# A change to a kernel

A Trainium2 kernel in raw Bass. Each change is traced through the code before it is run; then its result is given, and at the end why.

## The inputs

From the reference program:

~~~python
D_MODEL = 1024
BATCH = 1
SEQ = 512
DEPTH = 1
CTX_LEN = 256
GRID_W = 64
EPS = 1e-6
N_ATTN_HEADS = 8
ATTN_DH = 64
ATTN_DV = 2 * ATTN_DH
ATTN_QK_DIM = N_ATTN_HEADS * 2 * ATTN_DH
ATTN_V_DIM = N_ATTN_HEADS * ATTN_DV
ATTN_SCALE = ATTN_DH ** -0.5
ATTN_QBLOCK = 128
ROPE_THETA = 10000.0
ROPE_AXIS_DIM = ATTN_DH // 2
D_SSD = D_MODEL
SSD_HEADDIM = 64
SSD_HEADS = D_SSD // SSD_HEADDIM
SSD_GROUPS = 4
SSD_HPG = SSD_HEADS // SSD_GROUPS
SSD_STATE = 128
SSD_CONV_W = 3
SSD_CHUNK = 64
XBC_DIM = D_SSD + 2 * SSD_GROUPS * SSD_STATE
IN_SPLITS = (ATTN_QK_DIM, 2 * ATTN_QK_DIM, 2 * ATTN_QK_DIM + ATTN_V_DIM, 2 * ATTN_QK_DIM + ATTN_V_DIM + D_SSD, 2 * ATTN_QK_DIM + ATTN_V_DIM + D_SSD + XBC_DIM, 2 * ATTN_QK_DIM + ATTN_V_DIM + D_SSD + XBC_DIM + 2 * SSD_HEADS)
IN_COLS = IN_SPLITS[-1] + 2 * D_MODEL
N_EXPERTS = 64
EXPERT_FF = 256
SHARED_FF = 256
TOP_K = 8
N_EXPERT_GROUPS = 8
TOPK_GROUPS = 4
ROUTED_SCALE = 2.5
MOE_BLOCK = 128
DEPTH_2 = 2
HEAD_DIM = 64
def setup_inputs(seed=0):
    out = dict(first_inputs(seed))
    for name, value in second_inputs(seed + 1).items():
        if name != "x":
            out[name + "_2"] = value
    return out
def setup_inputs(seed=0):
    import zlib
    import numpy as np
    out = dict(_drawn_inputs(seed))
    spreads = {}
    factors = {'lam_k2': 2.92, 'd_skip': 2.817, 'conv_b_2': 4.95}
    for name, (base, spread) in spreads.items():
        noise = np.random.default_rng([zlib.crc32(name.encode()), seed]).standard_normal(out[name].shape)
        drawn = base * np.exp(spread * noise) if base else spread * noise
        out[name] = jnp.asarray(drawn.astype(out[name].dtype))
    for name, factor in factors.items():
        out[name] = (out[name] * factor).astype(out[name].dtype)
    return out
~~~

## The kernel

This version passes the check below. Parts that the changes do not touch are left out, as marked.

~~~python
import itertools
import numpy as np
import concourse.bass as bass
from concourse import mybir
from contextlib import ExitStack
F32 = mybir.dt.float32
ACT = mybir.ActivationFunctionType
ALU = mybir.AluOpType
AX = mybir.AxisListType.X
P = 128
D = 1024
KD = D // P
SEQ = 512
NT = SEQ // P
CTX = 256
NC = CTX // P
EPS = 1e-6
GW = 512
SLOTS = 2
F32R = mybir.dt.float32r
RAW_SLOTS, PART = 4, 2048
# ... lines 22 to 27 stand in the diff
        self.sem, self.n = sem, 0
    def __call__(self, eng, ins):
        self.n += 1
        ins.then_inc(self.sem, 1)
        eng.wait_ge(self.sem, self.n)
class Ring:
# ... lines 34 to 39 left out
class Chip:
    def __init__(self, nc, ctx, t):
# ... lines 42 to 45 left out
        self.ps = ctx.enter_context(nc.psum_tensor("banks", [P, 8, GW], F32))
# ... lines 47 to 56 left out
        self.ring = Ring(self.sb(ctx, "weights", [P, SLOTS, KD * GW]),
                         [self.sem(f"weights_landed{i}") for i in range(SLOTS)], self.sem("weights_used"))
        self.gate = self.sb(ctx, "gate_rows", [P, 2, D])
        self.split = SplitRing(self)
# ... lines 61 to 66 left out
    def sb(self, ctx, name, shape, dt=F32, lined=True):
        if lined and shape[0] == P and int(np.prod(shape[1:])) >= 2 * P:
            self.line_up(ctx)
        self.uid += 1
        start = (self.nc.sbuf_base + 31) // 32 * 32
        tensor = ctx.enter_context(self.nc.sbuf_tensor(f"{name}_{self.uid}", shape, dt))
        self.placed[id(tensor)] = (tensor, name, start, shape)
        return tensor
    def rounded(self, tensor):
        _, name, start, shape = self.placed[id(tensor)]
        self.uid += 1
        return self.nc.alloc_sbuf_tensor_at(f"{name}_r_{self.uid}", shape, F32R, offset=start)
    def over(self, tensor, name, shape, dt, skip=0):
# ... lines 80 to 84 left out
    def sem(self, name):
        self.uid += 1
        s = self.nc.alloc_semaphore(f"{name}_{self.uid}")
        self.sems.append(s)
        return s
# ... lines 90 to 104 left out
        for at, k, w, src in parts:
# ... lines 106 to 136 left out
        self.kept, self.settled, self.lent = None, False, None
# ... lines 138 to 150 left out
        self.lent = self.highs % 2
# ... lines 152 to 187 left out
    def high(self, c, act):
        if self.high_made:
            self.high_made = False
            return
        n = self.highs
        self.highs += 1
        act.wait_ge(self.landed[n % RAW_SLOTS], self.fill[n])
        if n in self.borrowed:
            act.wait_ge(self.used, self.borrowed[n][1])
        elif n - 2 in self.borrowed:
            act.wait_ge(self.used, n - 3)
        elif n >= 2:
            act.wait_ge(self.used, n - 1)
        z = self.sizes[n]
        c.nc.scalar.activation(self.pair(n)[0][:, 0:z], self.raw[n % RAW_SLOTS][:, 0:z], ACT.Copy).then_inc(self.high_ready, 1)
# ... lines 203 to 210 left out
        high, low = self.pair(n)
# ... lines 212 to 221 left out
def split_stage(c, pairs):
    nc = c.nc
    with ExitStack() as s:
        rounded = c.sem("values_rounded")
        block = s.enter_context(nc.Block())
        @block.scalar
        def _(act):
            for high, _, values in pairs:
                nc.scalar.activation(high, values, ACT.Copy).then_inc(rounded, 1)
        @block.vector
        def _(dve):
            for n, (high, low, values) in enumerate(pairs):
                dve.wait_ge(rounded, n + 1)
# ... lines 235 to 241 left out
        c.split.owed = 0
    c.nc.tensor.matmul(out, lhs[0], rhs[1], start=False, stop=False)
    return c.nc.tensor.matmul(out, lhs[1], rhs[0], start=False, stop=stop)
def warm(c, bank, n):
    for _ in range(n):
        c.nc.tensor.matmul(c.ps[:, bank, 0:P], c.ident[:], c.ident[:], start=True, stop=True)
# ... lines 248 to 264 left out
        at = (2 * k + v) * P
# ... lines 266 to 314 left out
DH = 64
# ... lines 316 to 318 left out
def dilated_attention(c, triples, pair, tiles):
    nc = c.nc
    J = len(triples)
    with ExitStack() as s:
# ... lines 323 to 382 left out
        def _(act):
            for i in range(J + 4):
                if i < J:
                    act.wait_ge(biased, i + 1)
                    nc.scalar.activation(pr[:, i % 3], pr[:, i % 3], ACT.Exp, bias=nm[:, i % 3:i % 3 + 1],
                                         scale=DH ** -0.5, accum_out=total[:, i % 3:i % 3 + 1]).then_inc(expd, 1)
# ... lines 389 to 427 left out
def project_heads(c, jobs, src, ahead=None, given=None, spare=(), scratch=None, pool_work=None, beside=None, tables=None, late=None, first=None, begun=None, opened=None):
    nc = c.nc
    ready = len(begun.pairs) if begun else 0
# ... lines 431 to 434 left out
    with ExitStack() as s:
# ... lines 436 to 510 left out
        def _(act):
# ... lines 512 to 515 left out
            for i, (job, w) in enumerate(works):
# ... lines 517 to 521 left out
                if w["rope"]:
                    if r >= 2:
                        act.wait_ge(roped, r - 1)
                    nc.scalar.activation(raw[:, r % 2, 0:n], bank, ACT.Copy, scale=w.get("scale", 1.0)).then_inc(rawed, 1)
                    r += 1
                else:
                    if w.get("shape"):
                        bank = w["shape"](bank)
                    nc.scalar.activation(w["out"], bank, ACT.Copy, scale=w.get("scale", 1.0)).then_inc(left, 1)
# ... lines 531 to 533 left out
        def _(dve):
# ... lines 535 to 552 left out
            for i, (job, w) in enumerate(works):
# ... lines 554 to 557 left out
                if w["rope"]:
# ... lines 559 to 562 left out
                    nc.vector.scalar_tensor_tensor(raw_low[:, 0:n], c.ps[0:w["m"], i % 4, 0:n], w.get("scale", 1.0), raw[:, r % 2, 0:n].bitcast(F32), ALU.mult, ALU.subtract).then_inc(lowed, 1)
# ... lines 564 to 571 left out
class Rows:
    def __init__(self, c, s, rs, mean=None):
        self.rs = rs
        self.mean = c.sb(s, "mean_square", [P, NT]) if mean is None else mean
        self.squared, self.lifted = c.sem("rows_squared"), c.sem("rows_lifted")
        self.rooted = c.sem("rows_rooted")
    def square(self, c, act, t, junk):
        c.nc.scalar.activation(junk, c.x[:, t], ACT.Square, scale=1.0 / 32, accum_out=self.mean[:, t:t + 1]).then_inc(self.squared, 1)
    def root(self, c, pool, t):
        at = slice(t, t + 1)
# ... lines 582 to 584 left out
        c.nc.gpsimd.tensor_tensor(self.rs[:, at], self.mean[:, at], c.half[:, 0:1], ALU.pow).then_inc(self.rooted, 1)
class Turn:
    def __init__(self, c, row, xg, rs, rooted, banks, high, low):
        self.row, self.xg, self.rs, self.rooted, self.banks, self.high, self.low = row, xg, rs, rooted, banks, high, low
        self.weighted, self.turned = c.sem("turn_weighted"), c.sem("turn_turned")
        self.highs, self.lows = c.sem("turn_high"), c.sem("turn_low")
    def weigh(self, c, dve, t):
        if t >= 2:
            dve.wait_ge(self.turned, 2 * (t - 1))
        if self.rooted:
            dve.wait_ge(self.rooted, t + 1)
        c.nc.vector.scalar_tensor_tensor(self.xg[:, t % 2], c.x[:, t], self.rs[:, t:t + 1], self.row, ALU.mult, ALU.mult).then_inc(self.weighted, 1)
    def turn(self, c, pe, t, settle=False):
        pe.wait_ge(self.weighted, t + 1)
# ... lines 599 to 614 left out
class Residual:
    def __init__(self, c, s, gain, ft):
        self.gain, self.ft = gain, ft
        self.mean = c.sb(s, "branch_mean", [P, NT])
        self.rs = c.sb(s, "branch_rstd", [P, NT])
        self.done, self.squared, self.lifted = c.sem("res_done"), c.sem("res_squared"), c.sem("res_lifted")
        self.rooted, self.fed, self.added = c.sem("res_rooted"), c.sem("res_fed"), c.sem("res_added")
# ... lines 622 to 632 left out
    def root(self, c, pool, t):
        at = slice(t, t + 1)
# ... lines 635 to 637 left out
        c.nc.gpsimd.tensor_tensor(self.rs[:, at], self.mean[:, at], c.half[:, 0:1], ALU.pow).then_inc(self.rooted, 1)
    def add(self, c, dve, t):
        dve.wait_ge(self.rooted, t + 1)
# ... lines 641 to 647 left out
        self.c, self.res, self.rows, self.turn = c, res, rows, turn
    def act(self, act):
        c, res, rows, turn = self.c, self.res, self.rows, self.turn
# ... lines 651 to 667 left out
        c, res, rows = self.c, self.res, self.rows
# ... lines 669 to 709 left out
        c, res, rows, turn = self.c, self.res, self.rows, self.turn
# ... lines 711 to 726 left out
        c, res, rows = self.c, self.res, self.rows
# ... lines 728 to 762 left out
class TurnPlain(Turn):
    def weigh(self, c, dve, t):
        if t >= 2:
            dve.wait_ge(self.turned, 2 * (t - 1))
        dve.wait_ge(self.rooted, t + 1)
# ... lines 768 to 770 left out
    def out_v(self, c, dve, t):
        dve.wait_ge(self.turned, 2 * t + 1)
        for k in range(4):
            to, frm = self.block(c, k, t)
            c.nc.vector.tensor_scalar(to, frm, c.scale2[:, k:k + 1], c.shift2[:, k:k + 1], ALU.mult, ALU.add)
    def out_a(self, c, act, t):
        act.wait_ge(self.turned, 2 * t + 2)
        for k in range(4, KD):
            to, frm = self.block(c, k, t)
# ... lines 780 to 782 left out
        c, res, rows, turn = self.c, self.res, self.rows, self.turn
# ... lines 784 to 812 left out
def final_product(c, pe, res, place, n):
    weights = []
# ... lines 815 to 818 left out
        high, low = weights[hf]
# ... lines 820 to 829 left out
def project_norm(c, w, groups, lhs, gain, scratch, rows_of, ahead, begun, rows_late=None):
# ... lines 831 to 833 left out
        rows, turn = rows_of(s, scratch[1])
# ... lines 835 to 872 left out
def ffn(c, l, big, src, gain, next_rows, ahead, early, store, opened, following):
    nc, t = c.nc, c.t
    w_up, w_down = t["w_up_2"][l], t["w_down_2"][l]
    with ExitStack() as s:
        gT = big.rearrange("p (k n) -> p k n", n=SEQ)
        ready = len(opened.pairs)
# ... lines 879 to 883 left out
        conv, bias = columns[:, 0:3], columns[:, 3]
# ... lines 885 to 904 left out
        own, first, second = (own_high, own_low), (src[0][:, 0:4], src[0][:, 4:8]), (src[1][:, 0:4], src[1][:, 4:8])
# ... lines 906 to 957 left out
        def _(act):
# ... lines 959 to 967 left out
            for f in range(KF + 1):
# ... lines 969 to 972 left out
                if f < KF:
                    for v in range(2):
# ... lines 975 to 978 left out
                        nc.scalar.activation(a[:, f % 2, v], c.ps[:, 2 * (f % 4) + v], ACT.Identity, scale=conv[:, 2, ch:ch + 1],
                                             bias=bias[:, ch:ch + 1]).then_inc(begun, 1)
# ... lines 981 to 1069 left out
class ForgetBeside:
# ... lines 1071 to 1076 left out
        self.ready, self.summed, self.parted = c.sem("forget_ready"), c.sem("forget_summed"), c.sem("forget_parted")
    def sp(self, sp):
# ... lines 1079 to 1082 left out
        sp.dma_start(self.bf[:], t["b_f_2"].unsqueeze(0).to_broadcast([P, B_HEADS])).then_inc(self.landed, 16)
        sp.dma_start(fx.pick[:], t["pick"]).then_inc(self.landed, 16)
    def pe(self, pe, i, left):
# ... lines 1086 to 1091 left out
        if i == 5:
            pe.wait_ge(self.ready, 5)
# ... lines 1094 to 1098 left out
    def act(self, act, i):
        c, fx = self.c, self.fx
        if i == 3:
            act.wait_ge(self.ready, 1)
            c.nc.scalar.activation(fx.e, fx.e, ACT.Exp, scale=-1.0).then_inc(self.ready, 1)
            act.wait_ge(self.ready, 2)
            c.nc.scalar.activation(fx.e, fx.e, ACT.Ln, bias=1.0).then_inc(self.ready, 1)
# ... lines 1106 to 1108 left out
    def dve(self, dve, i, left):
        c, fx, lf = self.c, self.fx, self.lf
        if i == 2:
# ... lines 1112 to 1116 left out
            c.nc.vector.scalar_tensor_tensor(fx.e, fx.z, -1.0, fx.z, ALU.mult, ALU.max).then_inc(self.ready, 1)
        if i == 4:
            dve.wait_ge(self.ready, 3)
            for n in (0, 2):
                c.nc.vector.scalar_tensor_tensor(lf[:, :, n * B_HEADS:(n + 1) * B_HEADS], fx.z, 0.0, fx.e, ALU.min, ALU.subtract).then_inc(self.ready, 1)
# ... lines 1122 to 1147 left out
        at = c.split.highs % 2
# ... lines 1149 to 1163 left out
def fox(c, t, room):
    nc = c.nc
    U = KD * NT
# ... lines 1167 to 1169 left out
    own = slice(0, DH), slice(DH, P)
# ... lines 1171 to 1281 left out
def block2(c, out, y_dram, acc):
    nc, t = c.nc, c.t
    gains = t["norm_gains_2"]
    def row(sp, dst, src, landed):
        sp.dma_start(dst, src.to_broadcast([P, D])).then_inc(landed, 16)
# ... lines 1287 to 1290 left out
    with ExitStack() as s2:
        kept = [c.over(acc, f"weight_part{i}", [P, PART], F32R, i * PART) for i in range(2)]
        kept += [c.sb(s2, f"weight_part{i}", [P, PART], F32R) for i in range(2, 4)]
        c.split.kept = kept if c.split.highs % 2 else kept[2:4] + kept[0:2]
        rows = c.sb(s2, "norm_rows", [P, 2, D])
# ... lines 1296 to 1298 left out
        rs, mean = c.shift2[:, 0:NT], c.scale2[:, 0:NT]
# ... lines 1300 to 1316 left out
        with ExitStack() as s:
            plain = c.sb(s, "oT_parts", [P, 2, KA, SEQ])
            rounded = c.rounded(plain)
# ... lines 1320 to 1322 left out
            with ExitStack() as sa:
# ... lines 1324 to 1354 left out
                for cc in range(4):
                    own = slice(cc * P, (cc + 1) * P)
# ... lines 1357 to 1437 left out
        c.split.kept = None
# ... lines 1439 to 1486 left out
SSD_H, SSD_G, SSD_P = 16, 4, 64
TC = NC + NT
# ... lines 1489 to 1530 left out
def front(c, h, hc, low, lowc, lam, cond, subln, ssd_gain, yT, xt, btok, bT, cT, taps, bias, loads, conv_first):
    nc, t = c.nc, c.t
    flat = lambda a: a[:].rearrange("p a b -> p (a b)")
    with ExitStack() as s:
# ... lines 1535 to 1549 left out
        rs = spare[:, 1648:1648 + TC]
# ... lines 1551 to 1556 left out
        silud = c.sem("cond_silu")
        halved = c.sem("half_set")
        summed, lifted, rooted = c.sem("fr_summed"), c.sem("fr_lifted"), c.sem("fr_rooted")
        scaled, turned = c.sem("fr_scaled"), c.sem("fr_turned")
        taken_v, taken_a = c.sem("fr_taken_v"), c.sem("fr_taken_a")
        done, rowed, columned, ready = c.sem("ada_done"), c.sem("ada_rows"), c.sem("ada_columns"), c.sem("ada_ready")
# ... lines 1563 to 1569 left out
        def place(i, z):
            to, tile = dst[i]
            return to[:, 4 * z:4 * z + 4, tile * P:(tile + 1) * P]
        @block.sync
        def _(sp):
# ... lines 1575 to 1587 left out
            sp.dma_start(lv, t["lambdas"].unsqueeze(0).to_broadcast([P, 4, 64])).then_inc(lambda_in, 16)
# ... lines 1589 to 1593 left out
        def _(pe):
# ... lines 1595 to 1611 left out
            def columns_of(i):
                pe.wait_ge(rowed, i + 1)
                if i >= 2:
                    pe.wait_ge(ready, i - 1)
# ... lines 1616 to 1618 left out
            pe.wait_ge(silud, 1)
# ... lines 1620 to 1636 left out
        def _(act):
            def square(i):
                if i:
                    act.wait_ge(summed, i)
                nc.scalar.activation(sq, src[i], ACT.Square, scale=1.0 / 32, accum_out=ss[:, i:i + 1]).then_inc(summed, 1)
# ... lines 1642 to 1644 left out
            def high(k):
                m = mcol[k // 4][:, :, k % 4]
                nc.scalar.activation(h[0][:, k], low[:, k], ACT.Identity, scale=m[:, 0, 0:1], bias=m[:, 1, 0:1]).then_inc(highs, 1)
                nc.scalar.activation(hc[0][:, k], lowc[:, k], ACT.Identity, scale=m[:, 0, 1:2], bias=m[:, 1, 1:2]).then_inc(highs, 1)
            act.wait_ge(columns_in, 16)
            nc.scalar.activation(cond[:], columns[:, COND:COND + 16].rearrange("p (k w) -> p k w", w=2), ACT.Silu).then_inc(silud, 1)
# ... lines 1651 to 1662 left out
            act.wait_ge(ready, 2)
# ... lines 1664 to 1668 left out
            act.wait_ge(ready, 4)
# ... lines 1670 to 1672 left out
        def _(pool):
            for n, (a, z) in enumerate(((0, 2), (2, NT), (NT, TC))):
# ... lines 1675 to 1678 left out
                nc.gpsimd.tensor_tensor(rs[:, a:z], ss[:, a:z], c.half[:, 0:z - a], ALU.pow).then_inc(rooted, 1)
        @block.vector
        def _(dve):
            L = lambda ins: c.vlink(dve, ins)
            def scale(i):
                dve.wait_ge(rooted, 1 + (i >= 2) + (i >= NT))
                if i >= 2:
                    dve.wait_ge(turned, 2 * i - 2)
                nc.vector.tensor_scalar(xs[:, i % 2], src[i], rs[:, i:i + 1], None, ALU.mult).then_inc(scaled, 1)
# ... lines 1688 to 1695 left out
            def column(i):
                kind, half = 1 - i % 2, i // 2
                m = mcol[half][:, i % 2]
                at = ADA_B + 8 * kind + 4 * half
                dve.wait_ge(columned, i + 1)
                b = columns[:, at:at + 4].unsqueeze(2).to_broadcast([P, 4, 2])
                ps = c.ps[:, 2 + i % 2, 0:8].rearrange("p (k w) -> p k w", w=2)
                if kind:
                    g = columns[:, PRE_MIX + 4 * half:PRE_MIX + 4 * half + 4].unsqueeze(2).to_broadcast([P, 4, 2])
                    L(nc.vector.tensor_tensor(m, ps, b, ALU.add))
                    nc.vector.scalar_tensor_tensor(m, m, 1.0, g, ALU.add, ALU.mult).then_inc(ready, 1)
                else:
                    nc.vector.tensor_tensor(m, ps, b, ALU.add).then_inc(ready, 1)
# ... lines 1709 to 1749 left out
            dve.wait_ge(ready, 2)
# ... lines 1751 to 1762 left out
            dve.wait_ge(ready, 4)
# ... lines 1764 to 1768 left out
def ssd(c, s0, w_in, h, hc, xt, yT, drow, first):
    nc, t = c.nc, c.t
    HG = SSD_H // SSD_G
    GP = HG * SSD_P
    bT = c.sb(s0, "B_T", [P, SSD_G, CTX + SEQ])
# ... lines 1774 to 1783 left out
    column = lambda n: plan_of_rows[:, P + n:P + n + 1]
    IS_LOW, MOVES, STAYS, OWN, ONE = 0, 1, 5, 9, 11
# ... lines 1786 to 1789 left out
    def z_step(pe, g, tile, k):
        if g not in z_weights:
            z_weights[g] = [a.rearrange("p (k n) -> p k n", n=GP) for a in c.split.take(pe)]
        at = (g * NT + tile) * GP
        return mm3(c, early_z[:, at:at + GP], [a[:, k, tile * P:(tile + 1) * P] for a in h], [a[:, k] for a in z_weights[g]], k == 0, k == KD - 1)
    with ExitStack() as s:
        btok = c.sb(s, "B_tokens", [P, TC, SSD_G * P], lined=False)
        with ExitStack() as b:
            taps = c.sb(b, "taps", [P, 3, 16])
            bias = c.sb(b, "conv_bias", [P, 16])
            arow = c.sb(b, "a_row", [P, 2 * SSD_H])
            dbias = c.sb(b, "dt_bias", [P, 2 * SSD_H])
            spare = c.rounded(hs[1])
            c.split.kept = [spare[:, n] for n in range(NT)]
            def loads(sp, landed):
                sp.dma_start(arow[:], t["a_log"].rearrange("a d h -> a (d h)").to_broadcast([P, 2 * SSD_H])).then_inc(landed, 16)
                sp.dma_start(dbias[:], t["dt_bias"].rearrange("a d h -> a (d h)").to_broadcast([P, 2 * SSD_H])).then_inc(landed, 16)
                sp.dma_start(tri[:], t["tri"].rearrange("a p n -> p a n")).then_inc(landed, 16)
                sp.dma_start(drow[:], t["d_skip"].to_broadcast([P, SSD_H])).then_inc(landed, 16)
                sp.dma_start(plan_of_rows[:], t["exponent"]).then_inc(landed, 16)
                return 5
            first(btok, bT, cT, taps, bias, loads, conv_tiles(w_in))
            conv_project(c, w_in, h, hc, xt, bT, cT, btok, taps, bias, yT[:].rearrange("p k n -> p (k n)"))
            xparts = c.rounded(c.x)[:].rearrange("p t d -> p (t d)")
            exponents = xparts[:, PART:2 * PART].rearrange("p (t h n) -> p t h n", t=NT, h=HG)
            building_r = xparts[:, PART:PART + SEQ]
            building = building_r.bitcast(F32)
            sums = bT[0:96, :, 0:P]
# ... lines 1818 to 1823 stand in the diff
                c.split.buffers(c, bb)
                first_z = c.split.highs + 1
                in_place = [c.rounded(c.ring.buf)[:].rearrange("p s n -> p (s n)")[:, n * PART:(n + 1) * PART] for n in range(RAW_SLOTS)]
                high_rooms = [xparts[:, 0:PART], c.rounded(c.gate)[:].rearrange("p t d -> p (t d)")]
                for n in range(SSD_G):
                    at = first_z + n
# ... lines 1830 to 1841 left out
                def _(pe):
                    w = c.split.take(pe)
                    for bank, parts, n in ((3, hc, CTX), (2, h, SEQ)):
                        for k in range(KD):
                            last = mm3(c, c.ps[0:2 * SSD_H, bank, 0:n], [a[:, k * 32:(k + 1) * 32] for a in w], [a[:, k] for a in parts], k == 0, k == KD - 1)
# ... lines 1847 to 1870 left out
                def _(act):
# ... lines 1872 to 1875 left out
                    for n, (bank, a, z1) in enumerate(((3, 0, CTX), (2, CTX, CTX + SEQ))):
                        act.wait_ge(across, n + 1)
                        nc.scalar.activation(raw[:, a:z1], c.ps[0:2 * SSD_H, bank, 0:z1 - a], ACT.Copy).then_inc(rawed, 1)
                    act.wait_ge(step, 2)
                    nc.scalar.activation(dt[:], dt[:], ACT.Exp, scale=-1.0).then_inc(step, 1)
                    act.wait_ge(step, 3)
                    nc.scalar.activation(dt[:], dt[:], ACT.Ln, bias=1.0).then_inc(step, 1)
# ... lines 1883 to 1890 left out
                def _(dve):
# ... lines 1892 to 1902 left out
                    nc.vector.tensor_tensor(da[:], dt[:], arow[:].unsqueeze(1).to_broadcast([P, TC, 32]), ALU.mult).then_inc(step, 1)
                    nc.vector.tensor_scalar(z[:], dt[:], TINY, None, ALU.max).then_inc(step, 1)
        c.split.kept = None
        units = [(tile, g) for pair in ((0, 2), (1, 3)) for tile in range(NT) for g in pair]
        heads4 = lambda a: a.rearrange("p (h q) -> p h q", q=SSD_P)
        def rows_of(i):
            tile, g = units[i]
            return xt[:, tile + NC, g * GP:(g + 1) * GP]
        with ExitStack() as b:
            wt = [ex[:, :, n:n + 16] for n in (16, 48)]
            xw = c.sb(b, "x_weighted", [P, 2, D], lined=False)
            weighted = [c.sem(f"st_weighted{i}") for i in range(2)]
            outer = c.sem("st_outer")
            wt_ready = c.sem("st_weights")
            kept = c.sem("st_kept")
            termed, rounded, split = c.sem("st_terms"), c.sem("st_terms_rounded"), c.sem("st_terms_split")
            z_half = c.sem("st_z_half")
            block = b.enter_context(nc.Block())
            plan = []
            for n in range(5):
                plan.append((0, n, max(n - 1, 0), max(n - 2, 0) if n else None))
                plan.append((1, (1, 0, 5, 4, 3)[n], (3, 3, 2, 1, 0)[n], (None, 3, 3, 2, 1)[n]))
            def weighs(i):
                d, ch, _, _ = plan[i]
                return xw[:, i % 2], xt[:, ch], wt[d][:, ch]
            @block.scalar
            def _(act):
# ... lines 1930 to 1967 stand in the diff
                        nc.gpsimd.tensor_copy(masks[:, ONES], c.ident[:])
            @block.tensor
            def _(pe):
                nc.tensor.matmul(c.ps[:, 7], pick, sums, start=True, stop=True).then_inc(termed, 1)
                left = z_steps[DT_Z + KD:]
                for i, (d, ch, _, _) in enumerate(plan):
                    if i:
                        for g, tile, k in left[ST_Z * (i - 1):ST_Z * i]:
                            if (g, tile, k) == (1, 2, 0):
                                pe.wait_ge(split, 1)
# ... lines 1978 to 1984 stand in the diff
                        last = nc.tensor.matmul(c.ps[:, 2 * (i % 2) + g // 2, (g % 2) * GP:(g % 2 + 1) * GP],
# ... lines 1986 to 1991 stand in the diff
                for d in range(2):
                    nc.vector.tensor_tensor(wt[d], dt[:, :, 16 * d:16 * d + 16], wt[d], ALU.mult).then_inc(wt_ready, 1)
                for i, (d, ch, to, frm) in enumerate(plan):
                    if i >= 2:
                        dve.wait_ge(kept, i - 1)
                    new = hs[d][:, to]
                    psum = c.ps[:, 2 * (i % 2):2 * (i % 2) + 2].rearrange("p b n -> p (b n)")
                    if frm is None:
                        dve.wait_ge(outer, i + 1)
                        nc.vector.tensor_copy(new, psum).then_inc(kept, 1)
                    else:
                        L(nc.vector.tensor_tensor(new.rearrange("p (h q) -> p h q", q=SSD_P), hs[d][:, frm].rearrange("p (h q) -> p h q", q=SSD_P),
# ... lines 2004 to 2022 stand in the diff
        skipped = c.sem("so_skip")
        mixed = c.sem("so_mixed")
        diag = c.sem("so_diagonal")
        ready = c.sem("so_ready")
        z_done = c.sem("so_z")
        silud = c.sem("so_silu")
        gated = c.sem("so_gated")
        squared = c.sem("so_squared")
        lifted = c.sem("so_lifted")
        rooted = c.sem("so_rooted")
        block = s.enter_context(nc.Block())
        U = len(units)
        late = [g >= 2 for _, g in units]
# ... lines 2036 to 2042 stand in the diff
                    if i >= 2:
                        pool.wait_ge(ready, i - 1)
                    nc.gpsimd.tensor_tensor(heads4(skip[i % 2]), heads4(rows_of(i)), drow[:, HG * g:HG * (g + 1)].unsqueeze(2).to_broadcast([P, HG, SSD_P]),
                                            ALU.mult).then_inc(skipped, 1)
                j = i - 2
                if j < 0:
                    continue
                at = slice(j, j + 1)
                pool.wait_ge(squared, j + 1)
# ... lines 2052 to 2057 stand in the diff
                if i < U:
# ... lines 2059 to 2079 stand in the diff
                    last.then_inc(done, 1)
                if i:
                    j = i - 1
                    b = 4 * (j % 2)
                    pe.wait_ge(mixed, j + 1)
                    for hd in range(HG):
                        last = nc.tensor.matmul(c.ps[:, b, GP + hd * SSD_P:GP + (hd + 1) * SSD_P], E[:, j % 3, 0, hd],
                                                rows_of(j)[:, hd * SSD_P:(hd + 1) * SSD_P], start=True, stop=True)
                    last.then_inc(diag, 1)
                if i < U and late[i]:
                    if tile == 0:
                        w = [a.rearrange("p (k n) -> p k n", n=GP) for a in c.split.take(pe)]
                    pe.wait_ge(expd, i + 1)
                    for k in range(KD):
                        last = mm3(c, c.ps[:, 4 * (i % 2) + 1, 0:GP], [a[:, k, tok] for a in h], [a[:, k] for a in w], k == 0, k == KD - 1)
                    last.then_inc(z_done, 1)
            pe.wait_ge(ready, U - 1)
            warm(c, 3, 14)
        @block.scalar
        def _(act):
            def square(j):
                act.wait_ge(gated, j + 1)
# ... lines 2102 to 2111 stand in the diff
                act.wait_ge(decayed, i + 1)
                nc.scalar.activation(E[:, i % 3].rearrange("p d h n -> p (d h n)"), c.ps[:, b + 1:b + 3].rearrange("p b n -> p (b n)"), ACT.Exp).then_inc(expd, 1)
                if i >= 2:
                    square(i - 2)
                if i == 4:
                    c.split.high(c, act)
                if late[i]:
                    n = lates(i)
                    act.wait_ge(z_done, n + 1)
                    nc.scalar.activation(sz[n % 2], c.ps[:, b + 1, 0:GP], ACT.Silu).then_inc(silud, 1)
            square(U - 2)
            square(U - 1)
# ... lines 2124 to 2132 stand in the diff
                if i:
                    tile, g = units[j]
                    ch = tile + NC
                    dve.wait_ge(done, j + 1)
                    if j:
                        dve.wait_ge(ready, j)
                    for d in range(2):
                        last = nc.vector.tensor_tensor(heads4(off[:, d * GP:(d + 1) * GP]), heads4(c.ps[:, 4 * (j % 2) + 3, d * GP:(d + 1) * GP]),
                                                       ex[:, ch, 32 * d + HG * g:32 * d + HG * (g + 1)].unsqueeze(2).to_broadcast([P, HG, SSD_P]), ALU.mult)
                    L(last)
# ... lines 2143 to 2158 stand in the diff
                        gate = sz[lates(j) % 2]
                    else:
                        at = (g * NT + tile) * GP
                        gate = z_kept[:, at:at + GP]
# ... lines 2163 to 2170 stand in the diff
        g, d, side, part, hd = r // 32, r // 16 % 2, r // 8 % 2, r // 4 % 2, r % 4
        sign = 1.0 if (d == 0) == (side == 0) else -1.0
        sel[32 * d + 16 * d + 4 * g + hd, r] = sign
        if side:
            sel[64 + 16 * d + 4 * g + hd, r] = 1.0
        sel[r, P] = -float(part)
        for other in range(4):
            sel[r, P + 1 + other] = float(side == 0 and hd == other)
            sel[r, P + 5 + other] = float(side == 1 and hd == other)
# ... lines 2180 to 2183 left out
def z_tiles(w_in):
    GP = D // SSD_G
    return [[(KD, GP, cols(w_in, Z0 + g * GP, GP))] for g in range(SSD_G)]
def conv_tiles(w_in):
    return [[(KD, P, cols(w_in, XBC0 + n * P, P))] for n in range(16)]
def dt_tiles(w_in):
    return [[(KD, 2 * SSD_H, cols(w_in, DT0, 2 * SSD_H))]]
def conv_project(c, w_in, h, hc, xt, bT, cT, btok, taps, bias, scratch):
    nc = c.nc
    N = 16
    ALL = CTX + SEQ
    parts = lambda i: ((0, CTX), (CTX, ALL)) if i < 12 else ((CTX, ALL),)
    with ExitStack() as s:
# ... lines 2197 to 2202 left out
        silud = c.sem("cp_silu")
# ... lines 2204 to 2216 left out
        def _(pe):
            for i in range(N + 1):
# ... lines 2219 to 2226 left out
                if i and i - 1 < 12:
                    j = i - 1
                    pe.wait_ge(silud, j + 1)
# ... lines 2230 to 2240 left out
        def _(act):
            c.split.high(c, act)
            for i in range(N + 2):
                if i + 1 < N:
                    c.split.high(c, act)
                if i < N:
                    act.wait_ge(done, i + 1)
                    if i >= 2:
                        act.wait_ge(silud, i - 1)
# ... lines 2250 to 2256 left out
                    nc.scalar.activation(feature(i), ua[:, i % 2, a:], ACT.Silu).then_inc(silud, 1)
# ... lines 2258 to 2346 left out
def diff_units(c, hh, qT, qp, kh, kl, v, o_low, o_parts, lam, gcol, scratch, following, opened):
# ... lines 2348 to 2350 left out
    U = len(units)
    halves_of = slice(0, 64), slice(64, P)
    with ExitStack() as s:
# ... lines 2354 to 2374 left out
        lifted, rooted, scaled = c.sem("du_lifted"), c.sem("du_rooted"), c.sem("du_scaled")
# ... lines 2376 to 2389 left out
        def _(pool):
            def root(j):
# ... lines 2392 to 2396 left out
                nc.gpsimd.tensor_tensor(ss[:, at], ss[:, at], c.half[:, 0:1], ALU.pow).then_inc(rooted, 1)
# ... lines 2398 to 2400 left out
            def parts(i):
# ... lines 2402 to 2404 left out
                if i >= 6:
                    pool.wait_ge(rooted, i - 5)
# ... lines 2407 to 2481 left out
        def _(act):
            def take_out(m):
                act.wait_ge(out_turned, m + 1)
                nc.scalar.activation(place(o_low, m), c.ps[:, 7, 3 * P:4 * P], ACT.Copy, scale=gcol[:]).then_inc(out_full, 1)
# ... lines 2486 to 2488 left out
            for i in range(1, U + 6):
# ... lines 2490 to 2504 left out
                if 0 <= j < U:
# ... lines 2506 to 2510 left out
                    nc.scalar.activation(ob[:, j % 3], c.ps[:, 7, 2 * P:3 * P], ACT.Copy, scale=rl[:, j % 4, 0:1]).then_inc(boxed, 1)
                if j >= 3:
                    take_out(j - 3)
                if 0 <= j < U:
                    act.wait_ge(boxed, j + 1)
                    nc.scalar.activation(sq, ob[:, j % 3], ACT.Square, scale=P ** -0.5, accum_out=ss[:, j:j + 1]).then_inc(squared, 1)
# ... lines 2517 to 2521 left out
        def _(dve):
            L = lambda ins: c.vlink(dve, ins)
            for i in range(1, U + 5):
                e, k, m = i - 1, i - 2, i - 5
                if m >= 0:
                    dve.wait_ge(rooted, m + 1)
# ... lines 2528 to 2547 left out
def merge(c, w_in, h, yT, o_parts, cond, early, opened):
    nc, t = c.nc, c.t
    with ExitStack() as s:
        mT = c.sb(s, "mergedT", [P, KD, SEQ])
        x_back = c.sem("x_back")
        with ExitStack() as b:
# ... lines 2554 to 2561 left out
            rs = c.sb(b, "rstd", [P, NT])
# ... lines 2563 to 2568 left out
            gates = c.sem("mg_gates")
# ... lines 2570 to 2575 left out
            STEPS = 4 * KD
# ... lines 2577 to 2588 left out
            def _(pool):
                for j in range(STEPS):
                    if j == 2:
                        for i, kind in enumerate((2, 5)):
                            nc.gpsimd.dma_start(c.gate[:, i], t["b_ada"][:, kind * D:(kind + 1) * D].to_broadcast([P, D])).then_inc(bias_in, 16)
# ... lines 2594 to 2597 left out
                for i, name in enumerate(("g_post_mix", "g_post_ffn")):
                    nc.gpsimd.dma_start(stage[i], t[name].to_broadcast([P, D])).then_inc(post_in, 16)
# ... lines 2600 to 2603 left out
            def _(pe):
# ... lines 2605 to 2614 left out
                for i in range(KD):
                    b0 = 4 * (i % 2)
                    for pair in range(2):
# ... lines 2618 to 2637 left out
                        last.then_inc(gates if pair == 0 else done, 1)
# ... lines 2639 to 2652 left out
            def _(act):
# ... lines 2654 to 2657 left out
                for i in range(KD):
# ... lines 2659 to 2661 left out
                    act.wait_ge(gates, i + 1)
# ... lines 2663 to 2677 left out
            def _(dve):
# ... lines 2679 to 2710 left out
                plan = iter(range(STEPS))
# ... lines 2712 to 2750 left out
EXPERTS, TOP_K, GROUPS, TOP_GROUPS, EF = 64, 8, 8, 4, 256
# ... lines 2752 to 2754 left out
TABLE = MOST_BLOCKS + 8
# ... lines 2756 to 2765 left out
def experts(c, s, h_dram, table, y_dram, acc, early):
# ... lines 2767 to 2775 left out
    lent = c.sb(s, "lent", [P, 5632])
# ... lines 2777 to 2796 left out
    bias, small, iota = carve([E]), carve([64 + 8]), carve([TABLE])
# ... lines 2798 to 2804 left out
    at = used[0]
# ... lines 2806 to 2830 left out
        for v, (w, sem) in enumerate(((gate_w, gate_in), (up_w, up_in))):
# ... lines 2832 to 2834 left out
    def ahead(sp):
        for i, m in enumerate((0, 3, 4)):
            sp.dma_start(tri[:, i], t["tri"][m]).then_inc(landed, 16)
        sp.dma_start(bias, t["router_bias"].to_broadcast([P, E])).then_inc(landed, 16)
        sp.dma_start(pay, t["payload"]).then_inc(landed, 16)
        sp.dma_start(small, t["rank"].to_broadcast([P, 72])).then_inc(landed, 16)
        sp.dma_start(iota, t["blocks"].to_broadcast([P, TABLE])).then_inc(landed, 16)
# ... lines 2842 to 2851 left out
    tab = c.sb(s, "block_rows", [P, N, 4], I32)
# ... lines 2853 to 2861 left out
    kept, logits_turned, ranked = c.sem("ro_logits_kept"), c.sem("ro_logits_turned"), c.sem("ro_ranked")
# ... lines 2863 to 2865 left out
    sh_up, sh_silud, sh_gated, sh_down, evicted = (c.sem(f"sh_{n}") for n in ("up", "silu", "gated", "down", "evicted"))
# ... lines 2867 to 2871 left out
    up_done, silud, gated = c.sem("up_done"), c.sem("silued"), c.sem("gated")
# ... lines 2873 to 2879 left out
    with ExitStack() as sb:
# ... lines 2881 to 2885 left out
        def _(sp):
# ... lines 2887 to 2899 left out
            def weights(p, b):
# ... lines 2901 to 3290 left out
        def _(dve):
# ... lines 3292 to 3311 left out
            for tile in range(NT):
                other = gs[:, tile].unsqueeze(1).to_broadcast([P, GROUPS, GROUPS])
                own = gs[:, tile].unsqueeze(2).to_broadcast([P, GROUPS, GROUPS])
# ... lines 3315 to 3434 left out
def combine_norm(c, y_dram, acc, turn, rows, load_row, ahead, room):
    nc = c.nc
    HALF = TOP_K // 2
    with ExitStack() as s:
# ... lines 3439 to 3441 left out
        rs = c.sb(s, "ffn_rstd", [P, NT])
# ... lines 3443 to 3445 left out
        squared, lifted, rooted = c.sem("co_squared"), c.sem("co_lifted"), c.sem("co_rooted")
# ... lines 3447 to 3622 left out
~~~

## The check

Each version is built for the chip and then run in the instruction-level simulator with its race detector on. The run must end, and the outputs must be finite and agree with the reference within bounds. A version can fail by a data race, a semaphore race, a deadlock, NaN or inf, wrong values, a read of memory that it has not written, or a refusal by the build. The simulator fills memory that was never written with NaN and refuses most reads of bytes that still belong to an earlier tile.

## Change 1, to the kernel above

~~~diff
--- before.py
+++ after.py
@@ -22,6 +22,7 @@
 LINE = 256
 EXPONENT_COLUMNS = P + 16
 DT_Z, ST_Z = 16, 6
+POOL_HEADS = 10
 TINY = 1.2e-38
 class Link:
     def __init__(self, sem):
@@ -1818,6 +1819,7 @@
             terms_r = c.rounded(bT)[:, :, P:2 * P]
             terms = terms_r.bitcast(F32)
             masks = c.rounded(tri)
+            own = c.rounded(bT)[:, :, 0:2 * P]
             with ExitStack() as bb:
                 z = c.sb(bb, "z", [P, TC, 2 * SSD_H])
                 raw = c.sb(bb, "dt_raw", [2 * SSD_H, CTX + SEQ])
@@ -1930,38 +1932,44 @@
                 def silu(n):
                     nc.scalar.activation(z_kept[:, n * GW:(n + 1) * GW], c.ps[:, 4 + n], ACT.Silu)
                 act.wait_ge(wt_ready, 2)
-                for i in range(1, len(plan), 2):
+                for i in range(len(plan)):
                     if i >= 2:
                         act.wait_ge(outer, i - 1)
                     to, rows, weights = weighs(i)
-                    for hd in range(SSD_H):
+                    for hd in range(POOL_HEADS, SSD_H):
                         at = slice(hd * SSD_P, (hd + 1) * SSD_P)
                         last = nc.scalar.activation(to[:, at], rows[:, at], ACT.Copy, scale=weights[:, hd:hd + 1])
                     last.then_inc(weighted[1], 1)
-                    if i == 1:
+                    if i == 0:
                         act.wait_ge(termed, 1)
                         nc.scalar.activation(building_r, c.ps[:, 7], ACT.Copy).then_inc(rounded, 1)
-                    if i == 5:
+                    if i == 3:
                         act.wait_ge(split, 1)
                         for hd in range(HG):
                             nc.scalar.activation(exponents[:, :, hd], terms, ACT.Identity, scale=column(MOVES + hd), bias=column(STAYS + hd))
-                act.wait_ge(z_half, 1)
-                act.wait_ge(weighted[0], 2)
-                silu(0)
-                silu(1)
-                c.split.high(c, act)
+                    if i == 4:
+                        for d in range(2):
+                            nc.scalar.activation(own[:, :, d * P:(d + 1) * P], terms, ACT.Identity, scale=column(OWN + d), bias=column(ONE + d))
+                    if i == 6:
+                        act.wait_ge(z_half, 1)
+                        act.wait_ge(weighted[0], 4)
+                        silu(0)
+                        silu(1)
+                    if i == 7:
+                        c.split.high(c, act)
                 act.wait_ge(z_half, 2)
                 silu(2)
                 silu(3)
             @block.gpsimd
             def _(pool):
                 pool.wait_ge(wt_ready, 2)
-                for i in range(0, len(plan), 2):
+                for i in range(len(plan)):
                     if i >= 2:
                         pool.wait_ge(outer, i - 1)
                     to, rows, weights = weighs(i)
-                    nc.gpsimd.tensor_tensor(to.rearrange("p (h q) -> p h q", q=SSD_P), rows.rearrange("p (h q) -> p h q", q=SSD_P),
-                                            weights.unsqueeze(2).to_broadcast([P, SSD_H, SSD_P]), ALU.mult).then_inc(weighted[0], 1)
+                    n = POOL_HEADS
+                    nc.gpsimd.tensor_tensor(heads4(to[:, 0:n * SSD_P]), heads4(rows[:, 0:n * SSD_P]), weights[:, 0:n].unsqueeze(2).to_broadcast([P, n, SSD_P]),
+                                            ALU.mult).then_inc(weighted[0], 1)
                     if i == 2:
                         nc.gpsimd.tensor_scalar(masks[:, GT], tri[:, GT], NEG, None, ALU.mult)
                         nc.gpsimd.tensor_scalar(masks[:, GE], tri[:, LT], NEG, None, ALU.mult)
@@ -1978,7 +1986,8 @@
                             last = z_step(pe, g, tile, k)
                             if k == KD - 1 and tile == NT - 1:
                                 last.then_inc(z_half, 1)
-                    pe.wait_ge(weighted[i % 2], i // 2 + 1)
+                    for made in weighted:
+                        pe.wait_ge(made, i + 1)
                     if i >= 2:
                         pe.wait_ge(kept, i - 1)
                     for g in range(SSD_G):
@@ -1986,6 +1995,8 @@
                                                 btok[:, ch, g * P:(g + 1) * P], xw[:, i % 2, g * GP:(g + 1) * GP], start=True, stop=True)
                     last.then_inc(outer, 1)
                 assert len(left) <= ST_Z * (len(plan) - 1)
+                pe.wait_ge(kept, len(plan) - 1)
+                warm(c, 0, 12)
             @block.vector
             def _(dve):
                 L = lambda ins: c.vlink(dve, ins)
@@ -2004,19 +2015,17 @@
                                                   ex[:, ch, 64 + 16 * d:80 + 16 * d].unsqueeze(2).to_broadcast([P, SSD_H, SSD_P]), ALU.mult))
                         dve.wait_ge(outer, i + 1)
                         nc.vector.tensor_tensor(new, new, psum, ALU.add).then_inc(kept, 1)
-                    if i == 2:
+                    if i == 1:
                         dve.wait_ge(rounded, 1)
                         nc.vector.scalar_tensor_tensor(terms_r, building.rearrange("p (t n) -> p t n", n=P), column(IS_LOW),
                                                        c.ps[:, 7].rearrange("p (t n) -> p t n", n=P), ALU.mult, ALU.add).then_inc(split, 1)
     with ExitStack() as s:
         E = c.sb(s, "decays_of_pairs", [P, 3, 2, HG, P])
-        own = c.sb(s, "exponent_weights", [P, 2, NT, P], F32R)
+        gates = c.sb(s, "silu_and_skip", [P, 4, GP])
         off = c.sb(s, "from_states", [P, 2 * GP])
         rs = c.sb(s, "z_rstd", [P, SSD_G * NT])
-        lent = [bT[:, i, 0:CTX] for i in range(SSD_G)]
-        sz, skip = lent[0:2], lent[2:4]
+        sz, skip = [gates[:, n] for n in (0, 1)], [gates[:, n] for n in (2, 3)]
         sq = c.sb(s, "squares", [P, GP])
-        built = c.sem("so_exponents_built")
         decayed = c.sem("so_exponents")
         done = c.sem("so_products")
         expd = c.sem("so_exp")
@@ -2036,7 +2045,6 @@
         lates = lambda i: sum(late[0:i])
         @block.gpsimd
         def _(pool):
-            pool.wait_ge(built, 1)
             for i in range(U + 2):
                 if i < U:
                     tile, g = units[i]
@@ -2052,6 +2060,8 @@
                 nc.gpsimd.tensor_scalar(rs[:, at], rs[:, at], EPS, None, ALU.add).then_inc(lifted, 1)
                 pool.wait_ge(lifted, j + 1)
                 nc.gpsimd.tensor_tensor(rs[:, at], rs[:, at], c.half[:, 0:1], ALU.pow).then_inc(rooted, 1)
+                pool.wait_ge(rooted, j + 1)
+                nc.gpsimd.tensor_scalar(rows_of(j), rows_of(j), rs[:, at], None, ALU.mult)
         @block.tensor
         def _(pe):
             for i in range(U + 1):
@@ -2059,21 +2069,19 @@
                     tile, g = units[i]
                     b = 4 * (i % 2)
                     block_rows = slice(32 * g, 32 * g + 32)
-                    if i >= 2:
-                        pe.wait_ge(ready, i - 1)
-                        if lates(i - 1):
-                            pe.wait_ge(silud, lates(i - 1))
+                    if i >= 2 and lates(i - 1):
+                        pe.wait_ge(silud, lates(i - 1))
                     tok = slice(tile * P, (tile + 1) * P)
                     for d, m in ((0, GT), (1, GE)):
                         nc.tensor.matmul(c.ps[:, b + 1 + d].rearrange("p (h n) -> p h n", n=P), masks[:, ONES], masks[:, m:m + 1].to_broadcast([P, HG, P]),
                                          start=True, stop=False)
-                    if i == 0:
-                        pe.wait_ge(built, 1)
                     for d in range(2):
-                        last = nc.tensor.matmul(c.ps[:, b + 1 + d], own[block_rows, d, tile], exponents[block_rows, tile].rearrange("p h n -> p (h n)"),
+                        last = nc.tensor.matmul(c.ps[:, b + 1 + d], own[block_rows, tile, d * P:(d + 1) * P], exponents[block_rows, tile].rearrange("p h n -> p (h n)"),
                                                 start=False, stop=True)
                     last.then_inc(decayed, 1)
                     nc.tensor.matmul(c.ps[:, b, 0:P], bT[:, g, CTX + tile * P:CTX + (tile + 1) * P], cT[:, g, tok], start=True, stop=True)
+                    if i >= 2:
+                        pe.wait_ge(ready, i - 1)
                     for d in range(2):
                         last = nc.tensor.matmul(c.ps[:, b + 3, d * GP:(d + 1) * GP], cT[:, g, tok], hs[d][:, tile, g * GP:(g + 1) * GP],
                                                 start=True, stop=True)
@@ -2102,10 +2110,6 @@
                 if j:
                     act.wait_ge(squared, j)
                 nc.scalar.activation(sq[:], rows_of(j), ACT.Square, scale=1.0 / 16, accum_out=rs[:, j:j + 1]).then_inc(squared, 1)
-            for d in range(2):
-                last = nc.scalar.activation(own[:, d], terms, ACT.Identity, scale=column(OWN + d), bias=column(ONE + d))
-            last.then_inc(built, 1)
-            act.wait_ge(built, 1)
             for i in range(U):
                 tile, g = units[i]
                 b = 4 * (i % 2)
@@ -2124,9 +2128,6 @@
         @block.vector
         def _(dve):
             L = lambda ins: c.vlink(dve, ins)
-            def norm(j):
-                dve.wait_ge(rooted, j + 1)
-                nc.vector.tensor_scalar(rows_of(j), rows_of(j), rs[:, j:j + 1], None, ALU.mult)
             c.split.low(c, dve)
             for i in range(U + 1):
                 j = i - 1
@@ -2143,16 +2144,14 @@
                     L(nc.vector.tensor_tensor(off[:, 0:GP], off[:, 0:GP], off[:, GP:], ALU.add))
                     dve.wait_ge(skipped, j + 1)
                     L(nc.vector.tensor_tensor(off[:, 0:GP], off[:, 0:GP], skip[j % 2], ALU.add))
+                    dve.wait_ge(diag, j + 1)
+                    nc.vector.tensor_tensor(rows_of(j), off[:, 0:GP], c.ps[:, 4 * (j % 2), GP:2 * GP], ALU.add).then_inc(ready, 1)
                 if i < U:
                     dve.wait_ge(expd, i + 1)
                     L(nc.vector.tensor_tensor(E[:, i % 3, 0], E[:, i % 3, 0], E[:, i % 3, 1], ALU.add))
                     dve.wait_ge(done, i + 1)
                     nc.vector.tensor_tensor(E[:, i % 3, 0], E[:, i % 3, 0], c.ps[:, 4 * (i % 2), 0:P].unsqueeze(1).to_broadcast([P, HG, P]), ALU.mult).then_inc(mixed, 1)
-                if i >= 4:
-                    norm(i - 4)
                 if i:
-                    dve.wait_ge(diag, j + 1)
-                    nc.vector.tensor_tensor(rows_of(j), off[:, 0:GP], c.ps[:, 4 * (j % 2), GP:2 * GP], ALU.add).then_inc(ready, 1)
                     dve.wait_ge(ready, j + 1)
                     if late[j]:
                         dve.wait_ge(silud, lates(j) + 1)
@@ -2163,8 +2162,6 @@
                     nc.vector.tensor_tensor(rows_of(j), rows_of(j), gate, ALU.mult).then_inc(gated, 1)
                 if i == 5:
                     c.split.low(c, dve)
-            for j in range(U - 3, U):
-                norm(j)
 def exponent_rows():
     sel = np.zeros((P, EXPONENT_COLUMNS), np.float32)
     for r in range(P):
~~~

### Trace

1. The diff in order.
- `POOL_HEADS = 10` is added.
- `own` becomes a view of `bT[:, :, 0:2P]`.
- State block, ACT and Pool: both engines weigh every `i`. ACT takes heads 10–15 and Pool takes 0–9, in `xw[:, i % 2]`. The `rounded`, exponent, `own`, silu and `high` work moves to new trips.
- State block, PE: waits on both `weighted` semaphores, then on `kept`, and warms bank 0.
- State block, DVE: the split moves to i == 1.
- Output block, buffers: `gates` replaces the old `own` tensor and holds `sz` and `skip`. `built` is removed.
- Output block, Pool: normalises `rows_of(j)`.
- Output block, PE: the `ready` wait moves below the `bT`×`cT` matmul.
- Output block, DVE: the diagonal add moves ahead of the E work, and `norm` is removed.

2. Weighing. `plan` has 10 entries. Pool adds one to `weighted[0]` per trip, and the last ACT head adds one to `weighted[1]`. PE waits for i+1 on each: 1 and 1 at i=0, 6 and 6 at i=5, 10 and 10 at i=9. Slot reuse waits `outer >= i-1`, so trip 2 waits for product 0. Pool writes columns 0:640 and ACT 640:1024, which are disjoint. Both operands are in SBUF, so GpSimd is legal.

3. Can the terms chain deadlock or overlap?
- PE issues `termed` first. ACT at i=0 copies bank 7 to `building_r` and raises `rounded`.
- DVE at i=1 needs `outer` 2 and then `rounded` 1, and raises `split`.
- ACT at i=3 waits `split` before writing `exponents`, whose bytes start on `building`. DVE has finished with those bytes.
- PE waits `split` at (1,2,0), which is bank 7, after DVE's trip 1. No cycle appears.

4. `own` shares bytes with `sums` (0:P) and `terms` (P:2P). PE has read `sums` before `termed`, which ACT awaited at i=0. At i=4, d=0 writes 0:P from `terms`. Then d=1 writes P:2P in place, element for element, with the same step on both sides. The exponents were read from `terms` at i=3 on the same queue. `own[block_rows, tile, d*P:(d+1)*P]` is 32×128, matching 32 exponent rows. The block's end stands between these writes and PE's reads. `sz` and `skip` have left `bT`, so nothing overwrites `own`.

5. Silu and `high`. At i=6 ACT waits `z_half` 1 and `weighted[0]` 4, which covers Pool trips 0–3. Those trips use `ch` 0, 1, 1 and 0, the only uses of chunks 0 and 1. The placement of `z_kept` is left out. `high` at i=7 follows ACT's own increment for trip 7, so PE can reach its z steps of trip 7 without ACT trip 8. The borrowed-slot arithmetic is left out, but nothing printed forms a cycle.

6. Warm on bank 0. Trip 8 uses banks 0 and 1, and trip 9 uses banks 2 and 3. `kept >= 9` means DVE has finished trip 8, so bank 0 is free.

7. Pool normalisation. The chain for unit j is `gated`, ACT `square`, `squared`, `lifted`, `rooted`, then the product in place. ACT's read of the rows ends before `squared`. Pool's read of `rs` follows its own `rooted` wait. Trips to U+1 cover j = 0..U-1. Pool at trip i waits for `squared` of unit i-2 only after issuing `skip(i)`, which DVE needs, and the `ready` i-1 wait ahead of `skip(i)` needs no skip past unit i-2, so no cycle forms.

8. `sz` and `skip` reuse. `skip[i % 2]` waits `ready` i-1, and DVE adds the skip before that increment. Late units alternate, so `sz[n % 2]` was last read by unit i-4. ACT's `square(i-2)` waits `gated` i-1 beforehand. `gates` is 4·256·4 = 4096 bytes, equal to the removed `own` of 2·4·128·4 bytes.

9. Moved `ready` wait: are exponent banks b+1 and b+2 free at unit i? ACT exp of unit i-2 read them. PE's previous trip waited `mixed` i-1, and DVE raised that only after `expd` i-1. The late silu reading b+1 is covered by `silud >= lates(i-1)`. Bank b+3 is written below the `ready` wait. These three banks close.

10. Is bank b free when `nc.tensor.matmul(c.ps[:, b, 0:P], ...)` now issues ahead of `pe.wait_ge(ready, i - 1)`? Take i=2, so b=0.
- PE trip 1 waits `mixed` 1, writes the diagonal of unit 0 to `c.ps[:, 0, 256:512]` and raises `diag` 1.
- Unit 1 has g=2, so it is late. PE then waits `expd` 2, an ACT event, and runs its z products.
- PE trip 2 sees `lates(1)` = 0 and has no `silud` wait. It writes banks 1 and 2, then bank 0 columns 0:128.
- DVE trip 1 waits `diag` 1 and reads `c.ps[:, 0, GP:2 * GP]` in the add that raises `ready` 1.
PE issues nothing between that makes it wait for `ready` 1.

11. Does another wait supply the order? At i=3, b=4: PE trip 2 waits `mixed` 2 and now `ready` 1, then the diagonal of unit 1 goes to bank 4. Unit 2 is not late, so trip 3 follows at once. It waits `silud` 1, an ACT event that needs only `z_done`. Then come four exponent matmuls and the write to bank 4, while DVE's read of bank 4 columns 256:512 is released by `diag` 2. The last case, i=15, has the same shape. `mixed` orders only DVE's earlier read of columns 0:P, and it precedes the diagonal. The removed early `ready` wait was the only cover for the diagonal read.

12. Does the disjoint column range excuse it? All 128 partitions are involved. The Trainium skill's PSUM page says a TensorE write and a VectorE access to one bank and quadrant collide even at disjoint columns, and it advises guarding by bank × quadrant. Data bytes stay intact by address, and `start=True` clears bits only, so a check by bytes alone would not complain. A check by bank finds an unordered pair from i=2 onward. A check that needs real overlap might miss it, since the exponent matmuls give DVE time.

13. Remaining DVE order. `off` is linked before the diagonal add, and `ready` is raised before the E work. PE's diagonal of unit j needs `mixed` j+1 from the previous DVE trip, so the earlier `diag` wait does not deadlock. E slot reuse at distance three follows PE's order through `decayed`.

14. Weighing: aliases, semaphore counts and space close. The riskiest new access is the hoisted bank-b matmul against DVE's diagonal read. No printed line orders it, and it matters on any schedule judged by ordering. The forecast is a PSUM bank conflict counted as a data race, with real doubt over whether the check works by bank or by bytes.

Verdict before the run: it fails with a data race (chance of passing: 42 in 100).

### Result

The version failed with a data race.

~~~text
PsumBankConflict: PSUM bank conflict (core 0): PE WRITE(banks) and the earlier DVE READ(banks) both use PSUM bank 0, partitions 0-31, and nothing orders them: the earlier instruction is DVE instruction #190 and engine PE is only synchronized with DVE instructions through #185.
Prior Instruction I-2960 : DVE TensorTensor wait:S[so_diagonal_132]>=1 out=[dt.float32@x_ssd_39_set+2048:[[6144, 128], [1, 256]]] in=[dt.float32@from_states_123_set:[[512, 128], [1, 256]], dt.float32@banks_set+256:[[4096, 128], [1, 256]]] op=AluOpType.add  update:S[so_ready_133]++1
Current Instruction I-2454 :  PE Matmult out=[dt.float32@banks_set:[[4096, 128], [1, 128]]] in=[dt.float32@C_T_41_set+128:[[2048, 128], [1, 128]], dt.float32@B_T_40_set+384:[[3072, 128], [1, 128]]] start_tensor_calc=True stop_tensor_calc=True tile_size=(128, 128) tile_position=(0, 0) 
~~~

## Trying a fix

Step 10 found this: DVE #190 reads `banks_set+256` for unit 0 after `so_diagonal_132` 1, while unit 2's matmul rewrites `banks_set` with PE ordered only through #185. The `ready` wait has to precede the bank-b product, but may stay below the exponent matmuls.

~~~diff
--- before.py
+++ after.py
@@ -2080,7 +2080,7 @@
                                                 start=False, stop=True)
                     last.then_inc(decayed, 1)
-                    nc.tensor.matmul(c.ps[:, b, 0:P], bT[:, g, CTX + tile * P:CTX + (tile + 1) * P], cT[:, g, tok], start=True, stop=True)
                     if i >= 2:
                         pe.wait_ge(ready, i - 1)
+                    nc.tensor.matmul(c.ps[:, b, 0:P], bT[:, g, CTX + tile * P:CTX + (tile + 1) * P], cT[:, g, tok], start=True, stop=True)
                     for d in range(2):
                         last = nc.tensor.matmul(c.ps[:, b + 3, d * GP:(d + 1) * GP], cT[:, g, tok], hs[d][:, tile, g * GP:(g + 1) * GP],
~~~

At unit i, `ready` i-1 shows that DVE finished the diagonal read of unit i-2, so bank b is free before the product. Banks b+1 and b+2 are covered by `mixed` and `silud`. No cycle forms: that `ready` needs only `diag` i-1, raised in PE's previous trip, and skips that Pool has already been allowed to issue. Counts and space stay unchanged. A later fault in the Pool normalisation or left-out lines could still show, but none is visible. Chance of passing: 88 in 100.

The patched version passed the check.

The run confirms the cure in the simulator; the patched version was not run on a chip. The patch gives up only the overlap of the `bT`×`cT` product with DVE's work up to and including the diagonal add that raises `ready` i-1, and the exponent matmuls stay ahead of `ready`. The forecast's claim that this `ready` needs only `diag` i-1 and the skips is false: DVE also waits for `done` before the add, and DVE's previous trip needs `expd` and, for late units, `silud`. None of these needs PE past the new wait. A wait at the top of the unit would also cure it, with more order than needed.

## Why change 1 failed

The deciding rule is that two engines may not touch one PSUM bank unordered, disjoint columns included; the check applies it, and the Trainium skill's PSUM page states it per bank and 32-partition quadrant. Before the change, `pe.wait_ge(ready, i - 1)` at the top of the unit protected these lines.

On a chip. A chip would be harmed if the accesses met in time: that page reports `PSUM_COLLISION` and mostly wrong data for the colliding reader (not run on a chip).

The trace in hindsight. Steps 10 and 11 decided it and hold: the pair of unit 0's diagonal read and unit 2's hoisted write was named before the run, and `silud` and `mixed` were rightly excluded as cover. Step 9 also holds, which is why the exponent matmuls could stay above the wait.

The result settles step 12's doubt: the check goes by bank and needs no overlapping columns. Step 5 left `z_kept`'s placement and the borrowed-slot arithmetic to unprinted lines; the pass of the patched version shows no fault there in the simulator.

To carry over. When a wait is moved below a matmul to start it earlier, list every pending read or write by another engine in that matmul's PSUM bank, on the 32-partition quadrants it writes and with other columns included, and find the wait that still orders each one.
